# A change to a kernel

A Trainium2 kernel in raw Bass. Each change is traced through the code before it is run; then its result is given, and at the end why.

## The inputs

From the reference program:

~~~python
D_MODEL = 1024
BATCH = 1
SEQ = 1024
DEPTH = 1
HEAD_DIM = 64
N_SWA_HEADS = 8
N_SWA_KV = 2
WINDOW = 128
BLOCK = 128
N_DSA_HEADS = 4
N_IDX_HEADS = 4
IDX_DIM = 64
TOPK_MAX = 256
N_MEM_HEADS = 4
MEM_LEN = 256
N_BRANCH = 3
D_FF = 4 * D_MODEL
ROPE_THETA = 10000.0
EPS = 1e-6
SWA_WIDTH = N_SWA_HEADS * HEAD_DIM
SWA_KV_WIDTH = N_SWA_KV * HEAD_DIM
DSA_WIDTH = N_DSA_HEADS * HEAD_DIM
MEM_WIDTH = N_MEM_HEADS * HEAD_DIM
IN_SPLITS = (SWA_WIDTH, SWA_KV_WIDTH, SWA_KV_WIDTH,
             DSA_WIDTH, HEAD_DIM, HEAD_DIM,
             N_IDX_HEADS * IDX_DIM, IDX_DIM, N_IDX_HEADS,
             MEM_WIDTH, N_BRANCH * D_MODEL)
D_IN = sum(IN_SPLITS)
D_MIX = D_MODEL
D_MLSTM = D_MIX // 2
D_POOL = D_MIX - D_MLSTM
N_MLSTM_HEADS = 4
HEAD_DIM_2 = D_MLSTM // N_MLSTM_HEADS
POOL_WINDOWS = (2, 4, 8, 16)
N_POOL_GROUPS = len(POOL_WINDOWS)
POOL_GROUP_DIM = D_POOL // N_POOL_GROUPS
N_DIRS = 2
N_GATE_COLS = N_DIRS * 2 * N_MLSTM_HEADS
D_FF_2 = 4 * D_MODEL
CHUNK = 128
def setup_inputs(seed=0):
    out = dict(first_inputs(seed))
    for name, value in second_inputs(seed + 1).items():
        if name != "x":
            out[name + "_2"] = value
    return out
def setup_inputs(seed=0):
    import zlib
    import numpy as np
    out = dict(_drawn_inputs(seed))
    spreads = {}
    factors = {'g_mix': 5.251,
     'b_gate': 8.0,
     'sinks': 33.816,
     'g_mem': 8.0,
     'g_mlp': 2.777,
     'b_igate_2': 41.58,
     'g_head_2': 5.01}
    for name, (base, spread) in spreads.items():
        noise = np.random.default_rng([zlib.crc32(name.encode()), seed]).standard_normal(out[name].shape)
        drawn = base * np.exp(spread * noise) if base else spread * noise
        out[name] = __import__('jax').numpy.asarray(drawn.astype(out[name].dtype))
    for name, factor in factors.items():
        out[name] = (out[name] * factor).astype(out[name].dtype)
    return out
~~~

## The kernel

This version passes the check below. Parts that the changes do not touch are left out, as marked.

~~~python
import numpy as np
import concourse.bass as bass
from concourse import mybir
from collections import namedtuple
from contextlib import ExitStack
def build(nc, a, out):
    f32, f32r, i32 = mybir.dt.float32, mybir.dt.float32r, mybir.dt.int32
    ALU = mybir.AluOpType
    ACT = mybir.ActivationFunctionType
    AX = mybir.AxisListType
    ds = bass.ds
    P = 128
    S, D = 1024, 1024
    NT = S // P
    HALF = 512
# ... lines 16 to 31 left out
    xr_d = [nc.dram_tensor(f"residual_scratch{k}", (P, NT, D), f32).ap() for k in range(2)]
# ... lines 33 to 39 left out
    with ctx:
        BASE = (nc.sbuf_base + 31) // 32 * 32
        def at(name, shape, dt, offset):
            return nc.alloc_sbuf_tensor_at(name, shape, dt, offset=BASE + offset)
        CH = 8 * 512 * 4
# ... lines 45 to 50 left out
        SLOT = 32768
        s0, s1, s2, s3 = [SLOT0 + i * SLOT for i in range(4)]
# ... lines 53 to 68 left out
        rst = misc("rst", [P, 3, 10])
# ... lines 70 to 86 left out
        one = misc("one", [P, 1])
# ... lines 88 to 93 left out
        rowv = misc("rowv", [P, D])
# ... lines 95 to 140 left out
        pd = [at(f"dsa_probs{i}", [P, D], f32, s2 + 4096 * i if i < 3 else s3 + 10240) for i in range(4)]
        ptd = [at(f"dsa_probsT{i}", [P, 512], f32, o) for i, o in enumerate(
# ... lines 143 to 150 stand in the diff
        lpart = at("local_part", [P, 8, 512], f32, s3)
# ... lines 152 to 159 stand in the diff
        wt = [at(f"wsum{i}", [P, 4, P], f32, 2 * CH + 28672 + 2048 * i) for i in range(2)]
        ru = [at("unit_raw0", [P, 8, 256], f32, RAW0), at("unit_raw1", [P, 8, 256], f32, 0)]
        hq = {p: (at(f"hq{p}_hi", [P, 4, HALF], f32r, o), at(f"hq{p}_lo", [P, 4, HALF], f32r, o + 8192))
              for p, o in ((1, s2), (2, s2 + 16384), (3, s3), (6, s3 + 16384), (5, s1), (7, s1 + 16384), (4, s0))}
        ft = [at(f"hfull{i}", [P, 4, HALF], f32, 8192 * i) for i in range(4)]
        stg = [at("hidden0", [P, 8, HALF], f32, 8192), at("hidden1", [P, 8, HALF], f32, s0 + 16384)]
# ... lines 166 to 178 stand in the diff
        PADDED = S + 16
        up = at("up", [P, PADDED], f32, s1 + 16544)
# ... lines 181 to 207 left out
        bank = [ctx.enter_context(nc.psum_tensor(f"bank{i}", [P, 512], f32)) for i in range(8)]
# ... lines 209 to 217 left out
        n_ss, n_v, n_sq, n_xn, n_tr, n_hi, n_lo = [sem("norm_" + n) for n in
# ... lines 219 to 230 left out
        d_sc, d_s, d_mx, d_ex, d_p, d_tr, d_pt, d_pv, d_oh, d_ol = [sem("dsa_" + n) for n in
            ("sc", "s", "mx", "ex", "p", "tr", "pt", "pv", "oh", "ol")]
        sel_done, sel_neg = sem("sel_done"), sem("sel_neg")
        ada_in, ada_s, ada_mm, ada_e, ada_ok = [sem("ada_in0"), sem("ada_in1")], sem("ada_sum"), sem("ada_mm"), sem("ada_e"), sem("ada_ok")
        o_in = sem("o_in")
        row_in, x_gain, x_kept = sem("row_in"), sem("x_gain"), sem("x_kept")
        n_mod = sem("norm_mod")
# ... lines 238 to 258 left out
        Late = namedtuple("Late", "sem base")
        u_in, ho_c, ho_s = [Late(xs_in[0], 80), Late(xs_in[1], 48)], [Late(s, 384) for s in g_out], [Late(s, 64) for s in st_in]
        a_in = [Late(la_in[0], 48), Late(la_in[1], 48), Late(la_in[2], 32), Late(o_in, 128)]
        b_in = [Late(s, 48) for s in x_in]
        xr_out, xr_in = Late(vec_in, 192), Late(mem_in, 16)
        w_s, wq_hi, wq_lo, made, c_add, c_rl, c_sq = [Late(s, 24) for s in (at_sc, at_s, at_mx, at_ex, at_pv, at_oh, at_ol)]
        sn = [Late(s, 24) for s in (at_p, at_tr, at_pt)]
# ... lines 266 to 272 stand in the diff
        def wide(w, row, tiles=4):
            return [w[row + (p // 2) * P:row + (p // 2 + 1) * P, (p % 2) * 512:(p % 2 + 1) * 512]
                    for p in range(2 * tiles)]
        C_PS, C_PD, C_OUT, C_FF = 11, 12, 13, 15
        GG, GP, GO = 28, 76, 124
# ... lines 278 to 285 left out
        C_V, C_G, C_O, C_U, C_K, C_QH, C_OUT2 = 15, 16, 17, 18, 19, 20, 21
        GV, GG2, GOO, GU, GQ, GO2 = 140, 148, 152, 160, 176, 184
        NU = 16
# ... lines 289 to 295 stand in the diff
        WAT = {v: i + 1 for i, v in enumerate(SPLIT)}
        H_READY = {1: 4, 2: 8, 5: 10, 6: 12, 7: 14, 4: 16, 3: 18}
# ... lines 298 to 301 left out
        STEPS = [(p, v) for p in ORDER2 for v in range(8)]
        NS = len(STEPS)
        STEP = {x: i for i, x in enumerate(STEPS)}
        CHAIN_X = (1, 6, 7, 4)
        TARGET = {1: (0, 0), 2: (0, 0), 5: (1, 1), 6: (0, 1), 3: (0, 1), 7: (1, 1), 4: (1, 0)}
        SUMMED = {5: 0, 6: 8, 7: 16, 4: 24}
# ... lines 308 to 313 stand in the diff
            return s - 4 if s < 50 else s - 2
# ... lines 315 to 324 left out
        def b_source(s):
            p, v = STEPS[s]
            if p in (1, 5, 6, 4):
                return chain_b[:, 2 * v:2 * v + 2, :]
            if p == 3:
                return kept_b[v // 4][:, 2 * (v % 4):2 * (v % 4) + 2, :]
            return b_raw[raw_slot(s)][:, :, :]
        def sum_bank(p, j):
            return bank[(0 if p in CHAIN_X else 4) + j]
# ... lines 334 to 342 left out
        def _(sp):
# ... lines 344 to 419 left out
            def hidden_out(k, u, sums):
# ... lines 421 to 426 left out
                sp.dma_start(hid_d[k][t0:t1, u // 2, :, u % 2, :].rearrange("i p t -> p i t"), stg[q][:, t0:t1, :])\
                    .then_inc((ho_s if sums else ho_c)[q].sem, 16)
            def ff_loads(k, raw_after, x0, win, wout):
                units = win.rearrange("(k p) (u f) -> u p k f", p=P, f=256)
                rows = wout.rearrange("(v e g p) n -> v g p e n", e=2, g=2, p=P)
# ... lines 432 to 434 left out
                unit(0)
# ... lines 436 to 442 stand in the diff
                        hidden_out(k, u - 1, False)
                    if u + 2 < NU:
                        sp.wait_ge(wq_lo.sem, wq_lo.base + NP * k + WAT[3, u])
# ... lines 446 to 448 left out
                def a_load(s):
                    p, v = STEPS[s]
                    if s == 0:
                        sp.wait_ge(wq_lo.sem, wq_lo.base + NP * (k + 1))
                    for q in range(2):
                        sp.wait_ge(ho_c[q].sem, ho_c[q].base + 16 * (8 * k + v + 1))
                        sp.wait_ge(ho_s[q].sem, ho_s[q].base + 16 * (8 * k + v + 1))
                    if s >= 4:
                        sp.wait_ge(a_lo.sem, a_lo.base + NS * k + raw_before(s) + 1)
                    sp.dma_start(a_raw[raw_slot(s)][:, :, :], hid_d[k][A_TILE[p], v]).then_inc(a_in[s % 4].sem, 16)
                def b_load(s):
# ... lines 460 to 462 left out
                    if s in (0, 4):
                        sp.wait_ge(made.sem, made.base + NP * k + AT[1 if s == 0 else 2, NU - 1])
                    if s == 8:
                        sp.wait_ge(c_add.sem, c_add.base + 48 * (k + 1))
                    if s in (10, 24):
                        sp.wait_ge(made.sem, made.base + NP * (k + 1))
                    if s >= 4:
                        sp.wait_ge(b_lo.sem, b_lo.base + NS * k + raw_before(s) + 1)
                    o = chain_b[:, 2 * v:2 * v + 2, :] if p == 1 else \
                        kept_b[v // 4][:, 2 * (v % 4):2 * (v % 4) + 2, :] if p == 6 else b_raw[raw_slot(s)][:, :, :]
                    n = 512 if p in (5, 6, 7) else 0
# ... lines 474 to 495 stand in the diff
            for t in range(NT):
                sp.wait_ge(x_gain, t + 1)
                sp.dma_start(x1_d[:, t, :], xs[:, t, :]).then_inc(x_kept, 16)
# ... lines 499 to 549 left out
        def _(pool):
# ... lines 551 to 576 left out
            def store(u):
                kind, b, g = UNITS[u]
                row = 2 * g * P if kind == "swa" else 6 * P
# ... lines 580 to 604 left out
            def split_lo(c, par):
                for p in range(8):
                    pool.wait_ge(w_hi, 8 * c + p + 1)
                    nc.gpsimd.tensor_tensor(W[par][1][:, p, :], raw[:, p % NRAW, :], W[par][0][:, p, :].bitcast(f32),
                                            ALU.subtract).then_inc(w_lo, 1)
# ... lines 610 to 625 left out
            def row(dst, src):
                pool.dma_start(dst[:, :], src.broadcast_to([P, D])).then_inc(row_in, 16)
# ... lines 628 to 683 left out
            def ff_b_sums(k):
                for p in (5, 6, 7, 4):
                    for v in range(8):
# ... lines 687 to 690 left out
                        pool.wait_ge(b_in[s % 4].sem, b_in[s % 4].base + 16 * (B_COUNT[52 + s % 4] * k + B_COUNT[s]))
                        if p != 7:
# ... lines 693 to 699 stand in the diff
                for k in (16, 40):
# ... lines 701 to 715 left out
            pool.wait_ge(x_gain, 8)
# ... lines 717 to 746 left out
            pool.wait_ge(y_sq, 32)
# ... lines 748 to 756 stand in the diff
            def split_hi(c, par, used, pieces=range(8)):
                for p in pieces:
                    act.wait_ge(w_in[p % NRAW], 16 * (2 * c + p // NRAW + 1))
                    if p == 0 and used is not None:
                        act.wait_ge(group_done, used)
                    n = WIDTH.get(c, 512) if isinstance(c, int) else 512
                    A_(W[par][0][:, p, 0:n], raw[:, p % NRAW, 0:n], ACT.Copy).then_inc(w_hi, 1)
            def norm_sums(src, tiles, base, first, n0):
                for j, t in enumerate(tiles):
                    if n0 + j:
                        act.wait_ge(n_ss, n0 + j)
# ... lines 768 to 770 left out
            def norm_hi(n0, groups):
                for n, (dst, gain, w) in enumerate(groups):
                    act.wait_ge(n_tr, n0 + n + 1)
# ... lines 774 to 938 left out
            def unit_hi(k, p, u):
                if p in (1, 2, 4):
                    act.wait_ge(u_in[u % 2].sem, u_in[u % 2].base + 16 * (8 * k + u // 2 + 1))
                else:
                    act.wait_ge(w_s.sem, w_s.base + 64 * k + 4 * u + SUM_AT[p])
                if u:
                    act.wait_ge(made.sem, made.base + NP * k + AT[p, u - 1])
                A_(wq[p][0][:, :, :], unit_operand(p, u), ACT.Copy).then_inc(wq_hi.sem, 1)
# ... lines 947 to 952 left out
            def row_sum(j, t, junk):
                act.wait_ge(n_ss, 10 + 4 * j + t % 4)
                A_(junk[:, :], xs[:, t, :], ACT.Square, accum_out=ss[:, t:t + 1]).then_inc(n_ss, 1)
            def roots(j, h):
                act.wait_ge(n_v, 3 + j)
                A_(rst[:, 0, 4 * h:4 * h + 4], rst[:, 1, 4 * h:4 * h + 4], ACT.Sqrt).then_inc(n_sq, 1)
            def stats(j, h, junk, ready):
                for t in range(4 * h, 4 * h + 4):
                    act.wait_ge(*ready(t))
                    row_sum(j, t, junk)
# ... lines 963 to 972 stand in the diff
                    act.wait_ge(f_tr.sem, f_tr.base + 16 * k + n + 1)
                    o, x = ft[2 * (n // 8) + i // 4][:, kk, :], XB[n % 4][:, :]
# ... lines 975 to 979 left out
                for n in range(8):
                    full(n)
                    act.wait_ge(h_f.sem, h_f.base + 16 * k + n + 1)
                    A_(hq[1 + n // 4][0][:, n % 4, :], ft[n // 4][:, n % 4, :], ACT.Copy).then_inc(h_hi.sem, 1)
# ... lines 984 to 996 left out
            def part_kept(k, u, i):
# ... lines 998 to 1003 left out
                A_(snap_of(u, i), bank[u % 2][:, :], ACT.Copy).then_inc(sn[i].sem, 1)
            def squared(k, u, i):
                x = stage_of(u)[:, i, :]
                if i == T_A12:
                    act.wait_ge(made.sem, made.base + NP * k + AT[4, u])
                    if u >= 2:
                        act.wait_ge(ho_c[(u + 1) % 2].sem, ho_c[(u + 1) % 2].base + 16 * (8 * k + u // 2))
# ... lines 1011 to 1017 left out
                A_(x, x, ACT.Relu).then_inc(f_r.sem, 1)
                act.wait_ge(f_r.sem, f_r.base + c)
                A_(x, x, ACT.Square).then_inc(c_sq.sem, 1)
# ... lines 1021 to 1028 stand in the diff
                        part_kept(k, u, 1)
                    elif p == 7:
                        part_kept(k, u, 2)
                    elif p == 4:
# ... lines 1033 to 1076 stand in the diff
                    A_(x, x, ACT.Identity, scale=amod[:, a0 + k:a0 + k + 1], bias=modc[:, b0 + k:b0 + k + 1])\
# ... lines 1078 to 1092 stand in the diff
            split_hi(C_O, 1, GG2)
            act.wait_ge(x_kept, 16 * 8)
            for n in range(4):
                act.wait_ge(group_done, GG2 + n + 1)
                A_(grow[:, 256 * n:256 * n + 256], bank[n][0:16, 0:256], ACT.Copy).then_inc(group_free, 1)
# ... lines 1098 to 1193 left out
            for n in range(8):
                act.wait_ge(y_v2, n + 1)
                A_(yT[n // 4][0][:, n % 4, :], yv[:, n % 2, :], ACT.Copy).then_inc(y_hi, 1)
            first_unit_hi(1, GO2 + 8)
# ... lines 1198 to 1203 stand in the diff
            count = [0]
            def link(ins):
                count[0] += 1
                ins.then_inc(chain, 1)
                dve.wait_ge(chain, count[0])
            def split_lo(c, par, pieces=range(8)):
                for p in pieces:
                    n = WIDTH.get(c, 512) if isinstance(c, int) else 512
                    dve.wait_ge(w_hi, 8 * c + p + 1)
                    tt(W[par][1][:, p, 0:n], raw[:, p % NRAW, 0:n], W[par][0][:, p, 0:n].bitcast(f32),
                       ALU.subtract).then_inc(w_lo, 1)
# ... lines 1215 to 1522 left out
            def half_rstd(j, h):
                dve.wait_ge(n_ss, 10 + 4 * j + 4)
                norm_rstd(4 * h, 4 * h + 4, 2 + j)
# ... lines 1526 to 1528 left out
            def unit_lo(k, p, u):
                dve.wait_ge(wq_hi.sem, wq_hi.base + NP * k + WAT[p, u])
                tt(wq[p][1][:, :, :], unit_operand(p, u), wq[p][0][:, :, :].bitcast(f32), ALU.subtract).then_inc(wq_lo.sem, 1)
# ... lines 1532 to 1535 left out
            for c in range(2):
# ... lines 1537 to 1540 left out
                for t in range(NT):
# ... lines 1542 to 1549 left out
                    if c == 1:
                        dve.wait_ge(group_free, g + 1)
                        dve.sem_inc(x_add, 1)
# ... lines 1553 to 1557 left out
            def hidden_added(k, u, i):
                x, q = stage_of(u)[:, i, :], 16 * k + u + 1
                p, b, j = {T_A11: (2, 2, 0), T_A22: (7, 3, 2), T_A21: (3, 3, 1)}[i]
                dve.wait_ge(made.sem, made.base + NP * k + AT[p, u])
                dve.wait_ge(sn[j].sem, sn[j].base + q)
                if u >= 2:
                    dve.wait_ge(h_s.sem, h_s.base + 64 * k + 4 * u - 4)
                    if i != T_A21:
# ... lines 1566 to 1575 stand in the diff
                    l = tsc(adac[:, :], x, cact[:, 0:1], None, ALU.mult)
                else:
                    l = stt(adac[:, :], x, cact[:, kk:kk + 1], adac[:, :], ALU.mult, ALU.add)
                l.then_inc(ada_s, 1)
                dve.wait_ge(ada_s, r + 1)
            def ff_setup(k):
                def low(p, i, n, j, w):
                    dve.wait_ge(h_hi.sem, h_hi.base + 18 * k + n + 1)
                    tt(hq[p][1][:, j:j + w, :], ft[i][:, j:j + w, :], hq[p][0][:, j:j + w, :].bitcast(f32), ALU.subtract)\
                        .then_inc(h_lo.sem, 1)
                for n in range(8):
                    low(1 + n // 4, n // 4, n, n % 4, 1)
                dve.wait_ge(h_lo.sem, h_lo.base + 18 * k + 8)
# ... lines 1589 to 1597 left out
                for r in range(2):
                    j = slice(2 * r, 2 * r + 2)
                    tt(ft[0][:, j, :], ft[3][:, j, :], ft[0][:, j, :], ALU.subtract).then_inc(ht_d.sem, 1)
# ... lines 1601 to 1608 left out
            def sum_ready(k, o, j):
                if j < 3:
                    dve.wait_ge(bk_done.sem, bk_done.base + 21 * k + 3 * o + j + 1)
                else:
                    dve.wait_ge(st_done.sem, st_done.base + NS * k + 8 * o + 8)
# ... lines 1614 to 1627 stand in the diff
                    if p == 2 and u:
                        hidden_added(k, u, T_A11)
                    elif p == 7:
                        hidden_added(k, u, T_A22)
# ... lines 1632 to 1711 stand in the diff
                    l = nc.vector.tensor_copy(gsel[:, 2 * i + d, 4 * d:4 * d + 4], ident[0:16, 8 * d + 4 * i:8 * d + 4 * i + 4])
# ... lines 1713 to 1856 left out
            for c in range(2):
                if c == 1:
                    first_unit_lo(1)
                for t in range(NT):
# ... lines 1861 to 1865 left out
                    tt(b, b, rowv[:, 512 * c:512 * c + 512], ALU.mult).then_inc(gt_x, 1)
# ... lines 1867 to 1869 left out
                    dve.sem_inc(group_free, 1)
                    if c == 1 and t == 5:
                        half_rstd(6, 0)
# ... lines 1873 to 1890 stand in the diff
            def product(out, pairs):
# ... lines 1892 to 1897 left out
            def group(g, b, width, pairs, rows=P):
                if not (isinstance(g, int) and g < 4):
                    pe.wait_ge(group_free, g - 3)
                product(bank[b][0:rows, 0:width], pairs).then_inc(group_done, 1)
            def chunk_ready(c):
                pe.wait_ge(w_lo, 8 * (c + 1))
            def transposes(n0, groups, first):
                for n, tiles in enumerate(groups):
                    if n0 + n >= 4:
                        pe.wait_ge(n_lo, n0 + n - 3)
                    if first(n):
                        pe.wait_ge(*first(n))
                    for j, src in enumerate(tiles):
                        l = nc.tensor.transpose(XB[(n0 + n) % 4][:, j * P:(j + 1) * P], src, ident[:, :])
                    l.then_inc(n_tr, 1)
# ... lines 1913 to 2001 left out
            def memory_queries(u):
                n, k0 = u // 4, 2 * (u % 4)
# ... lines 2004 to 2152 left out
            for c in range(2):
                par = (C_OUT + c) % 2
                chunk_ready(C_OUT + c)
                for t in range(NT):
                    if c == 0 and t % 4 == 0:
# ... lines 2158 to 2172 stand in the diff
                    if n % 8 == 0:
                        pe.wait_ge(n_xn, x0 + n // 2 + 4)
# ... lines 2175 to 2183 left out
                for m, (p, u) in enumerate(SEQ):
                    if u == 0:
                        pe.wait_ge(h_lo.sem, h_lo.base + 18 * k + H_READY[p])
                    pe.wait_ge(wq_lo.sem, wq_lo.base + NP * k + WAT[p, u])
# ... lines 2188 to 2198 left out
                    for q in range(4):
                        mm(o, lh[:, q, :], rh[:, q, :], start=(fresh and q == 0), stop=False, skip_group_check=True)
# ... lines 2201 to 2208 stand in the diff
                    pe.wait_ge(b_lo.sem, b_lo.base + NS * k + s + 1)
                    if s == 8 and k == 0:
                        pe.wait_ge(ada_ok, 1)
                    fresh = p in (1, 2, 5)
                    for e in range(2):
                        for j in range(4):
                            if s == 0 and e == 0 and j in (1, 3):
                                if j == 1:
# ... lines 2217 to 2222 stand in the diff
                            end = v == 7 and e == 1
                            mm(o, ra_hi[r][:, e, js], rb_hi[r][:, e, :], start=(fresh and v == 0 and e == 0), stop=False, skip_group_check=True)
                            mm(o, ra_hi[r][:, e, js], rb_lo[r][:, e, :], start=False, stop=False, skip_group_check=True)
                            l = mm(o, ra_lo[r][:, e, js], rb_hi[r][:, e, :], start=False, stop=end, skip_group_check=True)
                            if end and j < 3:
# ... lines 2228 to 2234 stand in the diff
                for n in range(8):
                    f, h = n // 2, n % 2
# ... lines 2237 to 2239 left out
            def by_token(c, g0, width, act_, second_half=None):
                par = c % 2
                chunk_ready(c)
                for t in range(NT):
                    if t == 4 and second_half:
                        second_half()
# ... lines 2246 to 2252 stand in the diff
                group(GG2 + n, n, 256, [((W[0][0][:, k, 0:P], W[0][1][:, k, 0:P]),
                                         (h2[n // 2][0][:, k, q], h2[n // 2][1][:, k, q])) for k in range(8)])
# ... lines 2255 to 2379 left out
~~~

## The check

Each version is built for the chip and then run in the instruction-level simulator with its race detector on. The run must end, and the outputs must be finite and agree with the reference within bounds. A version can fail by a data race, a semaphore race, a deadlock, NaN or inf, wrong values, a read of memory that it has not written, or a refusal by the build. The simulator fills memory that was never written with NaN and refuses most reads of bytes that still belong to an earlier tile.

## Change 1, to the kernel above

~~~diff
--- before.py
+++ after.py
@@ -143,8 +143,8 @@
             (s3, s3 + 2048, s3 + 14336, s3 + 16384, mcur[0] - 4096, mcur[0] - 2048))]
         oT = [act_pair("oT0", s0), act_pair("oT1", s1)]
         ROW0 = mcur[0] - 4096
-        adab = [at(f"ada{i}", [P, 2, 256], f32, ROW0 + 2048 * i) for i in range(2)]
-        adac = at("ada_sum", [P, 256], f32, ROW0 - 1024)
+        adab = [at(f"ada{i}", [P, 512], f32, ROW0 + 2048 * i) for i in range(2)]
+        adac = at("ada_sum", [P, 512], f32, 30720)
         mT = [act_pair("mT0", s2), act_pair("mT1", s3)]
         stage = [at(f"stage{i}", [P, 3, 512], f32, t3 + 6144 * i) for i in range(2)]
         late = at("stage_late", [P, 6, 512], f32, s0 + 20480)
@@ -152,8 +152,8 @@
         xs = at("xs", [P, NT, D], f32, s0)
         xn = at("xn", [P, NT, D], f32, s1)
         junk1 = at("junk1", [P, D], f32, s1 + 28672)
-        junk2 = [at("junk2_first", [P, D], f32, s3), at("junk2_second", [P, D], f32, 2 * CH + 4096)]
-        rowf = at("last_gain", [P, D], f32, 2 * CH)
+        junk2 = [at("junk2_first", [P, D], f32, s3), at("junk2_second", [P, D], f32, 2 * CH + 24576)]
+        rowf = at("last_gain", [P, D], f32, 2 * CH + 28672)
         h2 = [act_pair("h2_0", s2), act_pair("h2_1", s3)]
         wq = {p: (at(f"wq{p}_hi", [P, 4, P], f32r, 2 * CH + 4096 * (p - 1)),
                   at(f"wq{p}_lo", [P, 4, P], f32r, 2 * CH + 4096 * (p - 1) + 2048)) for p in range(1, 8)}
@@ -166,13 +166,13 @@
         snap = [at(f"part{i}", [P, HALF], f32, 24576 + 2048 * i) for i in range(3)]
         chain_b = at("chain_b", [P, 16, HALF], f32, s2)
         kept_b = [at("kept_b0", [P, 8, HALF], f32, s3), at("kept_b1", [P, 8, HALF], f32, 8192)]
+        gained_sum = [at(f"gained_sum{j}", [P, HALF], f32, 40960 + 2048 * j) for j in range(4)]
         RING = (s3 + 16384, s1, s1 + 16384)
         ra_hi, ra_lo, rb_hi, rb_lo = [[at(f"ring_{n}{i}", [P, 2, HALF], f32r, o + 4096 * j) for i, o in enumerate(RING)]
                                       for j, n in enumerate(("a_hi", "a_lo", "b_hi", "b_lo"))]
         a_raw = [at(f"a_raw{i}", [P, 2, HALF], f32, o) for i, o in enumerate((0, 4096, RAW0, RAW0 + 4096))]
         b_raw = [at(f"b_raw{i}", [P, 2, HALF], f32, 24576 + 4096 * i) for i in range(4)]
         xq = at("xn_first", [P, 4, D], f32, 8192)
-        xres = [at("residual0", [P, 4, D], f32, 8192), at("residual1", [P, 4, D], f32, s3)]
         qhT = at("qhT", [P, 4, S], f32, s0)
         khT = at("khT", [P, 4, S], f32, s0 + 16384)
         vx = at("vx", [P, NT, 4, P + 1], f32, s1)
@@ -266,7 +266,7 @@
         h_s, f_tr, h_f, h_hi, h_lo, ht_d, ht_p = [Late(s, 24) for s in (r_ab, r_q, r_tr, r_ev, is_sc, is_r, is_s)]
         a_hi, a_lo, b_hi, b_lo, b_s = [Late(s, 32) for s in (tk_cand, tk_sign, d_s, d_ex, d_p)]
         st_done, bk_done = Late(d_tr, 48), Late(d_pt, 48)
-        ev, x_fin, f_r = Late(d_sc, 16), Late(d_mx, 16), Late(d_pv, 16)
+        ev, f_r = Late(d_sc, 16), Late(d_pv, 16)
         w1 = a["w_in"][0]
         def kpieces(w, col, width):
             return [w[k * P:(k + 1) * P, col:col + width] for k in range(8)]
@@ -289,7 +289,8 @@
         SEQ = [(1, 0)]
         for u in range(NU):
             following = [(1, u + 1)] if u + 1 < NU else []
-            SEQ += [(2, u), (6, u), (5, u), (7, u)] + ([(4, u), (3, u)] + following if u == 0 else following + [(4, u), (3, u)])
+            SEQ += [(2, u)] + ([(5, u), (6, u)] if u == 0 else [(6, u), (5, u)]) + [(7, u)]
+            SEQ += [(4, u), (3, u)] + following if u == 0 else following + [(4, u), (3, u)]
         AT = {v: i + 1 for i, v in enumerate(SEQ)}
         NP = len(SEQ)
         SPLIT = [v for v in SEQ if v[1] == 0] + [(p, u + 1) for p, u in SEQ if u + 1 < NU]
@@ -308,6 +309,15 @@
         B_COUNT = {}
         for s, (p, v) in enumerate(STEPS):
             B_COUNT[s] = B_COUNT.get(s - 4, 0) + (0 if p == 3 else 1)
+        ADA_AT = (0, 1, 1, 1, 2, 1, 1, 1)
+        ADA_OPS = {}
+        for m in range(8, 104):
+            n, j = (m - 8) // 8, m % 8
+            ADA_OPS[m] = [8 * n + sum(ADA_AT[:j]) + i for i in range(ADA_AT[j])]
+        def unit_split_at(p, u):
+            if u:
+                return (p,)
+            return {1: (), 2: (), 5: (), 6: (), 7: (1, 2, 5, 6, 7)}.get(p, (p,))
         def raw_slot(s):
             return s % 4 if s < 48 else s % 2
         def raw_before(s):
@@ -436,7 +446,8 @@
                 for t in range(NT):
                     sp.wait_ge(x_add, x0 + t + 1)
                     sp.dma_start(xr_d[k][:, t, :], xs[:, t, :]).then_inc(xr_out.sem, 16)
-                sp.wait_ge(h_lo.sem, h_lo.base + 18 * k + 18)
+                sp.wait_ge(h_lo.sem, h_lo.base + 18 * k + 12)
+                sp.wait_ge(ht_p.sem, ht_p.base + 4 * k + 4)
                 unit(1)
                 for u in range(NU):
                     if u:
@@ -474,22 +485,18 @@
                     g = 1 if p in (2, 6, 4) else 0
                     sp.dma_start(o, rows[v, g][:, :, n:n + 512]).then_inc(b_in[s % 4].sem, 16)
                 for s in range(NS):
-                    if s == 4:
+                    if s == 6:
                         hidden_out(k, NU - 1, False)
                         hidden_out(k, NU - 1, True)
-                        if k == 0:
-                            sp.wait_ge(made.sem, made.base + NP)
-                            sp.wait_ge(ho_c[1].sem, ho_c[1].base + 16 * 8)
-                            sp.wait_ge(ho_s[1].sem, ho_s[1].base + 16 * 8)
-                            sp.dma_start(xs[:, 0:4, :], xr_d[k][:, 0:4, :]).then_inc(xr_in.sem, 16)
-                            sp.dma_start(xs[:, 4:8, :], xr_d[k][:, 4:8, :]).then_inc(xr_in.sem, 16)
                     a_load(s)
                     b_load(s)
-                    if s == 49 and k:
-                        sp.wait_ge(b_lo.sem, b_lo.base + NS + 48)
-                        for h in range(2):
-                            sp.dma_start(xres[h][:, :, :], xr_d[k][:, 4 * h:4 * h + 4, :])\
-                                .then_inc(xr_in.sem, 16)
+                    if 3 <= s < 11:
+                        if s == 3:
+                            sp.wait_ge(made.sem, made.base + NP * (k + 1))
+                        elif s == 7:
+                            sp.wait_ge(ho_c[1].sem, ho_c[1].base + 16 * 8 * (k + 1))
+                            sp.wait_ge(ho_s[1].sem, ho_s[1].base + 16 * 8 * (k + 1))
+                        sp.dma_start(xs[:, s - 3, :], xr_d[k][:, s - 3, :]).then_inc(xr_in.sem, 16)
             ff_loads(0, C_OUT + 2, 0, a["w_mlp_in"][0], a["w_mlp_out"][0])
             win2 = a["w_in_2"][0]
             load_chunk(C_V, kpieces(win2, 1024, 512))
@@ -693,7 +700,7 @@
                             pool.wait_ge(b_lo.sem, b_lo.base + NS * k + STEP[{5: 1, 6: 5, 4: 6}[p], v] + 1)
                         nc.gpsimd.tensor_tensor(o, x, y, ALU.subtract).then_inc(b_s.sem, 1)
             ff_sums(0)
-            pool.wait_ge(ada_s, 192)
+            pool.wait_ge(ada_s, 96)
             row(rowv, a["g_final"].rearrange("(o n) -> o n", o=1))
             pool.wait_ge(ada_ok, 1)
             with nc.allow_non_contiguous_dma(reason="two rows of the modulation, from columns"):
@@ -748,9 +755,10 @@
             pool.wait_ge(mod_out, 32)
             row(rowv, mod_row(2))
             ff_sums(1)
+            pool.wait_ge(made.sem, made.base + NP * 2)
+            pool.wait_ge(row_in, 16 * 3)
+            row(rowf, a["g_final_2"].rearrange("(o n) -> o n", o=1))
             ff_b_sums(1)
-            pool.wait_ge(x_fin.sem, x_fin.base + 1)
-            row(rowf, a["g_final_2"].rearrange("(o n) -> o n", o=1))
         @block.scalar
         def _(act):
             A_ = nc.scalar.activation
@@ -963,10 +971,10 @@
                 roots(j, h)
             def ada_load(q):
                 if q >= 2:
-                    act.wait_ge(ada_s, 2 * q - 2)
-                n, kk = q // 4, 2 * (q % 4)
-                act.dma_start(adab[q % 2][:, :, :], a["w_ada_2"][0].rearrange("(k p) n -> p k n", p=P)
-                              [:, kk:kk + 2, n * 256:(n + 1) * 256]).then_inc(ada_in[q % 2], 16)
+                    act.wait_ge(ada_s, q - 1)
+                n, kk = q // 8, q % 8
+                act.dma_start(adab[q % 2][:, :], a["w_ada_2"][0][kk * P:(kk + 1) * P, n * 512:(n + 1) * 512])\
+                    .then_inc(ada_in[q % 2], 16)
             def ff_setup(k):
                 def full(n):
                     i, kk = n % 8, n % 4
@@ -1021,8 +1029,13 @@
             def ff(k):
                 if k == 0:
                     ada_load(0)
+                    ada_load(1)
                 ff_setup(k)
                 for m, (p, u) in enumerate(SEQ):
+                    if k == 0:
+                        for r in ADA_OPS.get(m - 1, ()):
+                            if r + 2 < 96:
+                                ada_load(r + 2)
                     if p == 1 and u:
                         part_kept(k, u, 0)
                     elif p == 6:
@@ -1033,44 +1046,49 @@
                         if u in (0, NU - 1):
                             squared(k, u, T_A22)
                         squared(k, u, T_A12)
-                    if k == 0 and m < 95:
-                        ada_load(m + 1)
                     if u + 1 < NU:
-                        unit_hi(k, p, u + 1)
+                        for p_ in unit_split_at(p, u):
+                            unit_hi(k, p_, u + 1)
                     if p == 6:
                         squared(k, u, T_A11)
                     elif p == 1 and u >= 2:
                         squared(k, u - 1, T_A22)
                     elif p == 2 and u:
                         squared(k, u - 1, T_A21)
+                    if u == NU - 1 and p in (7, 4):
+                        step_hi(k, 0 if p == 7 else 1)
                 squared(k, NU - 1, T_A21)
-                for s, (p, v) in enumerate(STEPS):
-                    if s < 3:
-                        act.wait_ge(made.sem, made.base + NP * k + AT[(6, 5, 7)[s], NU - 1])
-                    else:
-                        act.wait_ge(st_done.sem, st_done.base + NS * k + s - 2)
-                    act.wait_ge(a_in[s % 4].sem, a_in[s % 4].base + 16 * (14 * k + s // 4 + 1))
-                    A_(ra_hi[s % 3][:, :, :], a_raw[raw_slot(s)][:, :, :], ACT.Copy).then_inc(a_hi.sem, 1)
-                    if p in SUMMED:
-                        act.wait_ge(b_s.sem, b_s.base + 32 * k + SUMMED[p] + v + 1)
-                    else:
-                        act.wait_ge(b_in[s % 4].sem, b_in[s % 4].base + 16 * (B_COUNT[52 + s % 4] * k + B_COUNT[s]))
-                    A_(rb_hi[s % 3][:, :, :], b_source(s), ACT.Copy).then_inc(b_hi.sem, 1)
-                    if s >= 49 and s < 53 and not k:
-                        if s == 49:
-                            act.wait_ge(b_lo.sem, b_lo.base + 48)
-                            act.wait_ge(ev.sem, ev.base + 20)
-                        row_sum(2, s - 49, junk2[0])
-                        if s == 52:
-                            roots(2, 0)
-                if k:
-                    stats(8, 0, junk2[1], lambda t: (x_fin.sem, x_fin.base + t + 1))
-                    stats(9, 1, junk2[1], lambda t: (x_fin.sem, x_fin.base + t + 1))
+                for s in range(2, NS):
+                    step_hi(k, s)
+                    if 42 <= s < 46:
+                        if s == 42:
+                            act.wait_ge(ev.sem, ev.base + 28 * k + 20)
+                        row_sum(8 if k else 2, s - 42, junk2[1])
+                        if s == 45:
+                            roots(8 if k else 2, 0)
+                    if 48 <= s < 52 and not k:
+                        act.wait_ge(x_gain, s - 47)
+                        row_sum(3, s - 48, junk2[0])
+                        if s == 51:
+                            roots(3, 0)
+            def step_hi(k, s):
+                p, v = STEPS[s]
+                if s < 3:
+                    act.wait_ge(made.sem, made.base + NP * k + AT[(6, 5, 7)[s], NU - 1])
+                else:
+                    act.wait_ge(st_done.sem, st_done.base + NS * k + s - 2)
+                act.wait_ge(a_in[s % 4].sem, a_in[s % 4].base + 16 * (14 * k + s // 4 + 1))
+                A_(ra_hi[s % 3][:, :, :], a_raw[raw_slot(s)][:, :, :], ACT.Copy).then_inc(a_hi.sem, 1)
+                if p in SUMMED:
+                    act.wait_ge(b_s.sem, b_s.base + 32 * k + SUMMED[p] + v + 1)
+                else:
+                    act.wait_ge(b_in[s % 4].sem, b_in[s % 4].base + 16 * (B_COUNT[52 + s % 4] * k + B_COUNT[s]))
+                A_(rb_hi[s % 3][:, :, :], b_source(s), ACT.Copy).then_inc(b_hi.sem, 1)
             for h in range(2):
                 stats(h, h, junk1, lambda t: (x_add, 1 + t))
             ff(0)
-            def norm_mod_hi(n0, m0, a0, b0, half):
-                for n in range(8 * half, 8 * half + 8):
+            def norm_mod_hi(n0, m0, a0, b0, tiles):
+                for n in tiles:
                     h, k = n // 8, n % 8
                     x = XB[(n0 + n) % 4][:, :]
                     act.wait_ge(n_tr, n0 + n + 1)
@@ -1078,15 +1096,17 @@
                         .then_inc(n_mod, 1)
                     act.wait_ge(n_mod, m0 + n + 1)
                     A_(h2[h][0][:, k, :], x, ACT.Copy).then_inc(n_hi, 1)
-            stats(3, 0, junk2[0], lambda t: (x_gain, t + 1))
+            act.wait_ge(b_lo.sem, b_lo.base + NS)
+            norm_mod_hi(24, 0, 0, 0, range(4))
+            split_hi(C_V, 1, GO + 16, range(4))
+            norm_mod_hi(24, 0, 0, 0, range(4, 8))
+            split_hi(C_V, 1, GO + 16, range(4, 8))
             stats(4, 1, junk2[0], lambda t: (ev.sem, ev.base + 21 + t))
-            split_hi(C_V, 1, GO + 16)
-            norm_mod_hi(24, 0, 0, 0, 0)
             stats(5, 1, junk2[0], lambda t: (x_gain, t + 1))
             qscale = float(np.float32(P ** -0.5))
             for n in range(8):
                 if n == 4:
-                    norm_mod_hi(24, 0, 0, 0, 1)
+                    norm_mod_hi(24, 0, 0, 0, range(8, 16))
                     split_hi(C_G, 0, GV)
                 act.wait_ge(group_done, GV + n + 1)
                 A_(vx[:, n, :, 0:P], bank[n % 4][:, :].rearrange("p (h e) -> p h e", e=P), ACT.Copy).then_inc(group_free, 1)
@@ -1198,6 +1218,10 @@
             for h in range(2):
                 stats(6 + h, h, junk1, lambda t: (x_add, 16 + 1 + t))
             ff(1)
+            stats(9, 1, junk2[1], lambda t: (ev.sem, ev.base + 28 + 21 + t))
+            act.wait_ge(ada_ok, 2)
+            for t in range(4, 8):
+                A_(xs[:, t, :], xs[:, t, :], ACT.Copy, scale=rst[:, 0, t:t + 1]).then_inc(n_mod, 1)
         @block.vector
         def _(dve):
             tt, tsc, stt = nc.vector.tensor_tensor, nc.vector.tensor_scalar, nc.vector.scalar_tensor_tensor
@@ -1566,10 +1590,9 @@
                         dve.wait_ge(ho_c[(u + 1) % 2].sem, ho_c[(u + 1) % 2].base + 16 * (8 * k + u // 2))
                 tt(x, bank[b][:, :], snap_of(u, j), ALU.add).then_inc(c_add.sem, 1)
             def modulation(r):
-                n, kk, q = r // 8, r % 8, r // 2
-                x = adab[q % 2][:, kk % 2, :]
-                if kk % 2 == 0:
-                    dve.wait_ge(ada_in[q % 2], 16 * (q // 2 + 1))
+                n, kk = r // 8, r % 8
+                x = adab[r % 2][:, :]
+                dve.wait_ge(ada_in[r % 2], 16 * (r // 2 + 1))
                 if kk == 0:
                     if n:
                         dve.wait_ge(ada_mm, n)
@@ -1614,14 +1637,14 @@
             def evict(k, o, j):
                 p = ORDER2[o]
                 h, n = TARGET[p]
-                x = xs[:, 4 * h + j, 512 * n:512 * n + 512]
+                x, b = xs[:, 4 * h + j, 512 * n:512 * n + 512], sum_bank(p, j)[:, :]
                 sum_ready(k, o, j)
-                if p in (2, 3, 7) or not k:
-                    if o:
-                        dve.wait_ge(ev.sem, ev.base + 28 * k + 4 * o - 4 + j + 1)
-                    tt(x, x, sum_bank(p, j)[:, :], ALU.add).then_inc(ev.sem, 1)
-                else:
-                    nc.vector.tensor_copy(x, sum_bank(p, j)[:, :]).then_inc(ev.sem, 1)
+                if k:
+                    link(tt(gained_sum[j][:, :], b, rowv[:, 512 * n:512 * n + 512], ALU.mult))
+                    b = gained_sum[j][:, :]
+                if o:
+                    dve.wait_ge(ev.sem, ev.base + 28 * k + 4 * o - 4 + j + 1)
+                tt(x, x, b, ALU.add).then_inc(ev.sem, 1)
             def ff(k, beside):
                 ff_setup(k)
                 for m, (p, u) in enumerate(SEQ):
@@ -1632,80 +1655,76 @@
                     elif p == 3:
                         hidden_added(k, u, T_A21)
                     if u + 1 < NU:
-                        unit_lo(k, p, u + 1)
-                    if k == 0 and m < 96:
-                        modulation(2 * m)
-                        modulation(2 * m + 1)
+                        for p_ in unit_split_at(p, u):
+                            unit_lo(k, p_, u + 1)
+                    if k == 0:
+                        for r in ADA_OPS.get(m, ()):
+                            modulation(r)
+                    if u == NU - 1 and p in (7, 4):
+                        step_lo(k, 0 if p == 7 else 1)
                 if k == 0:
-                    dve.wait_ge(ada_mm, 24)
+                    dve.wait_ge(ada_mm, 12)
                     tt(modc[:, :], bank[4][:, 0:48], cols[:, c_ada:c_ada + 48], ALU.add).then_inc(ada_ok, 1)
                     dve.wait_ge(ada_ok, 1)
                     for i, (g, sc) in enumerate(((c_gmix2, 8), (c_gffn2, 32))):
                         link(tsc(amod[:, 8 * i:8 * i + 8], modc[:, sc:sc + 8], 1.0, None, ALU.add))
                         link(tt(amod[:, 8 * i:8 * i + 8], amod[:, 8 * i:8 * i + 8], cols[:, g:g + 8], ALU.mult))
-                for s, (p, v) in enumerate(STEPS):
-                    r = s % 3
-                    dve.wait_ge(a_hi.sem, a_hi.base + NS * k + s + 1)
-                    tt(ra_lo[r][:, :, :], a_raw[raw_slot(s)][:, :, :], ra_hi[r][:, :, :].bitcast(f32), ALU.subtract)\
-                        .then_inc(a_lo.sem, 1)
-                    dve.wait_ge(b_hi.sem, b_hi.base + NS * k + s + 1)
-                    tt(rb_lo[r][:, :, :], b_source(s), rb_hi[r][:, :, :].bitcast(f32), ALU.subtract).then_inc(b_lo.sem, 1)
-                    if s >= 8 and v == 1:
-                        if s == 9 and not k:
-                            dve.wait_ge(xr_in.sem, xr_in.base + 32)
+                for s in range(2, NS):
+                    step_lo(k, s)
+                    if s >= 8 and s % 8 == 1:
+                        if s in (9, 25):
+                            dve.wait_ge(xr_in.sem, xr_in.base + 128 * k + (64 if s == 9 else 128))
+                        if s == 9 and k:
+                            dve.wait_ge(row_in, 16 * 3)
                         for j in range(4):
                             evict(k, s // 8 - 1, j)
-                    if s >= 50:
-                        beside(s)
+                    beside(s)
+            def step_lo(k, s):
+                r = s % 3
+                dve.wait_ge(a_hi.sem, a_hi.base + NS * k + s + 1)
+                tt(ra_lo[r][:, :, :], a_raw[raw_slot(s)][:, :, :], ra_hi[r][:, :, :].bitcast(f32), ALU.subtract)\
+                    .then_inc(a_lo.sem, 1)
+                dve.wait_ge(b_hi.sem, b_hi.base + NS * k + s + 1)
+                tt(rb_lo[r][:, :, :], b_source(s), rb_hi[r][:, :, :].bitcast(f32), ALU.subtract).then_inc(b_lo.sem, 1)
             def norm_first_half(s):
-                if s == 52:
+                if s == 45:
                     half_rstd(2, 0)
                     dve.wait_ge(row_in, 16)
-                for t in {53: (0,), 54: (1, 2), 55: (3,)}.get(s, ()):
-                    gained(t, 0, rowv)
-            def scaled(x, y, res, fin):
-                link(tt(x, y, rowv[:, 0:512] if fin == 2 else rowv[:, 512:1024] if fin == 1 else rowv[:, :], ALU.mult))
-                l = tt(x, x, res, ALU.add)
-                if fin == 1:
-                    link(l)
-                else:
-                    l.then_inc(x_fin.sem, 1)
-            def residual_first_half(s):
-                n = s - 50
-                if n == 0:
-                    dve.wait_ge(xr_in.sem, xr_in.base + 64)
-                    dve.wait_ge(row_in, 16 * 3)
-                    dve.wait_ge(ev.sem, ev.base + 28 + 24)
-                if n < 4:
-                    scaled(xs[:, n, :], xs[:, n, :], xres[0][:, n, :], 0)
-                else:
-                    for t in (2 * (n - 4), 2 * (n - 4) + 1):
-                        x = xs[:, 4 + t, 512:1024]
-                        scaled(x, x, xres[1][:, t, 512:1024], 1)
+                if s in (46, 47, 48, 50):
+                    gained({46: 0, 47: 1, 48: 2, 50: 3}[s], 0, rowv)
+                if s == 51:
+                    half_rstd(3, 0)
+                for t in {52: (0, 1), 53: (2, 3)}.get(s, ()):
+                    tsc(xq[:, t, :], xs[:, t, :], rst[:, 0, t:t + 1], None, ALU.mult).then_inc(n_xn, 1)
+            def last_first_half(s):
+                if s == 45:
+                    half_rstd(8, 0)
+                    dve.wait_ge(row_in, 16 * 4)
+                if s in (46, 47, 48, 50):
+                    gained({46: 0, 47: 1, 48: 2, 50: 3}[s], 8, rowf)
             def gained(t, g0, gain):
                 link(tsc(xs[:, t, :], xs[:, t, :], rst[:, 0, t:t + 1], None, ALU.mult))
                 tt(xs[:, t, :], xs[:, t, :], gain[:, :], ALU.mult).then_inc(x_gain, 1)
                 dve.wait_ge(x_gain, g0 + t + 1)
-            ff(0, norm_first_half)
-            for j in range(4):
-                evict(0, 6, j)
-            def norm_mod_lo(n0, half):
-                for n in range(8 * half, 8 * half + 8):
+            def norm_mod_lo(n0, tiles):
+                for n in tiles:
                     h, k = n // 8, n % 8
                     dve.wait_ge(n_hi, n0 + n + 1)
                     tt(h2[h][1][:, k, :], XB[(n0 + n) % 4][:, :], h2[h][0][:, k, :].bitcast(f32), ALU.subtract)\
                         .then_inc(n_lo, 1)
-            half_rstd(3, 0)
-            for t in range(4):
-                tsc(xq[:, t, :], xs[:, t, :], rst[:, 0, t:t + 1], None, ALU.mult).then_inc(n_xn, 1)
+            ff(0, norm_first_half)
+            norm_mod_lo(24, range(4))
+            split_lo(C_V, 1, range(4))
+            norm_mod_lo(24, range(4, 8))
+            for j in range(4):
+                evict(0, 6, j)
+            split_lo(C_V, 1, range(4, 8))
             half_rstd(4, 1)
-            split_lo(C_V, 1)
-            norm_mod_lo(24, 0)
             for t in range(4, 8):
                 gained(t, 0, rowv)
             half_rstd(5, 1)
             half_rows(1)
-            norm_mod_lo(24, 1)
+            norm_mod_lo(24, range(8, 16))
             link(nc.vector.memset(gsel[:, :, :], 0.0))
             for i in range(2):
                 for d in range(2):
@@ -1873,18 +1892,14 @@
                         half_rows(0)
             half_rstd(7, 1)
             half_rows(1)
-            ff(1, residual_first_half)
+            ff(1, last_first_half)
             for j in range(4):
-                x = xs[:, 4 + j, 0:512]
-                sum_ready(1, 6, j)
-                scaled(x, sum_bank(4, j)[:, :], xres[1][:, j, 0:512], 2)
-            half_rstd(8, 0)
-            dve.wait_ge(row_in, 16 * 4)
-            for t in range(4):
-                gained(t, 8, rowf)
+                evict(1, 6, j)
             half_rstd(9, 1)
+            dve.sem_inc(ada_ok, 1)
             for t in range(4, 8):
-                gained(t, 8, rowf)
+                dve.wait_ge(n_mod, 16 + t - 3)
+                tt(xs[:, t, :], xs[:, t, :], rowf[:, :], ALU.mult).then_inc(x_gain, 1)
         @block.tensor
         def _(pe):
             mm = nc.tensor.matmul
@@ -2158,15 +2173,17 @@
                         pe.wait_ge(st_lo, 8 * (t // 4 + 1))
                     g = GO + 8 * c + t
                     group(g, g % 4, 512, [(tok(mT, k, t), (W[par][0][:, k, :], W[par][1][:, k, :])) for k in range(8)])
-            def norm_transposes(n0, x0, h):
-                rows = xn[:, 4:8] if h else xq[:, 0:4]
-                transposes(n0 + 8 * h, [[rows[:, j, k * P:(k + 1) * P] for j in range(4)] for k in range(8)],
-                           lambda n: (n_xn, x0 + 4 * (h + 1)) if n == 0 else None)
-                pe.wait_ge(n_lo, n0 + 8 * h + 8)
+            def second_half_transposes():
+                transposes(32, [[xn[:, 4 + j, k * P:(k + 1) * P] for j in range(4)] for k in range(8)],
+                           lambda n: (n_xn, 26) if n == 0 else None)
+                pe.wait_ge(n_lo, 40)
+            def first_half_transposes(k0):
+                transposes(24 + k0, [[xq[:, j, k * P:(k + 1) * P] for j in range(4)] for k in range(k0, k0 + 4)],
+                           lambda n: (n_xn, 22) if n == 0 else None)
             def modulation(n):
                 pe.wait_ge(ada_s, 8 * n + 8)
-                for e in range(2):
-                    l = mm(bank[4][:, 2 * n + e:2 * n + e + 1], adac[:, e * P:(e + 1) * P], one[:, :], start=True, stop=True)
+                for e in range(4):
+                    l = mm(bank[4][:, 4 * n + e:4 * n + e + 1], adac[:, e * P:(e + 1) * P], one[:, :], start=True, stop=True)
                 l.then_inc(ada_mm, 1)
             def ff(k, x0, g1):
                 for n in range(16):
@@ -2201,8 +2218,8 @@
                         mm(o, lh[:, q, :], rl[:, q, :], start=False, stop=False, skip_group_check=True)
                         l = mm(o, ll[:, q, :], rh[:, q, :], start=False, stop=(q == 3), skip_group_check=True)
                     l.then_inc(made.sem, 1)
-                    if k == 0 and m % 4 == 0 and 4 <= m <= 96:
-                        modulation(m // 4 - 1)
+                    if k == 0 and m % 8 == 1 and m >= 17:
+                        modulation((m - 17) // 8)
                 for s, (p, v) in enumerate(STEPS):
                     oi, r = s // 8, s % 3
                     pe.wait_ge(a_lo.sem, a_lo.base + NS * k + s + 1)
@@ -2217,6 +2234,8 @@
                                     pe.wait_ge(c_rl.sem, c_rl.base + 16 * (k + 1))
                                 else:
                                     pe.wait_ge(c_add.sem, c_add.base + 48 * (k + 1))
+                            if k == 0 and s >= 54 and j == 0 and e == s - 54:
+                                first_half_transposes(4 * e)
                             if v == 0 and e == 0 and oi >= 2:
                                 pe.wait_ge(ev.sem, ev.base + 28 * k + 4 * {5: 1, 6: 0, 3: 2, 7: 3, 4: 5}[p] + j + 1)
                             o, js = sum_bank(p, j)[:, :], slice(j * P, (j + 1) * P)
@@ -2228,7 +2247,7 @@
                                 l.then_inc(bk_done.sem, 1)
                     l.then_inc(st_done.sem, 1)
             ff(0, 10, GO + 16)
-            norm_transposes(24, 18, 0)
+            pe.wait_ge(n_lo, 32)
             def transposed(c, g0, behind=lambda n: None):
                 par = c % 2
                 chunk_ready(c)
@@ -2246,7 +2265,7 @@
                     group(g0 + t, t % 4, width, [(tok(act_, k, t), (W[par][0][:, k, 0:width], W[par][1][:, k, 0:width]))
                                                  for k in range(8)])
             pe.wait_ge(ev.sem, ev.base + 28)
-            by_token(C_V, GV, 512, h2, lambda: norm_transposes(24, 18, 1))
+            by_token(C_V, GV, 512, h2, second_half_transposes)
             chunk_ready(C_G)
             for n in range(4):
                 q = slice((n % 2) * 256, (n % 2) * 256 + 256)
~~~

### Trace

1. Hunks in order.
 - adab becomes two [P,512] buffers with the same 2048 bytes each. adac becomes [P,512] at 30720.
 - junk2[1] moves to 57344 and rowf to 61440 (CH is 16384). gained_sum is new at 40960..49152. xres and x_fin go.
 - SEQ swaps 5 and 6 for u=0. ADA_OPS and unit_split_at are new.
 - SP: unit(1) waits h_lo 12 and ht_p 4. The last hidden_out moves to s=6. The residual reload becomes eight one-row DMAs at s=3..10 on xr_in.
 - Pool: the ada_s target is 96, and the rowf load is earlier.
 - ACT: ada_load, split batches, step_hi 0 and 1 pulled forward, row_sum inside the steps, norm_mod_hi by tiles, a scaling tail.
 - DVE: modulation, evict with gained_sum, step_lo, beside functions, a new tail.
 - PE: modulation in 12 groups, first-half transposes inside steps 54 and 55.

2. SEQ and splits. For u=0 the order is 1,2,5,6,7,4,3,(1,1). P5 before P6: hidden_added adds bank 3 for T_A22 after 7 and for T_A21 after 3, while part_kept copies bank[u%2]. The two products sit in different banks, so the swap keeps the sums. Unit 1 is split in one batch 1,2,5,6,7 at (7,0), then 4, then 3. SPLIT lists (p,u+1) in the same order, so WAT agrees. unit_hi(7,1) waits made AT[7,0], which needs nothing of unit 1. No cycle appears in the printed lines. The banks' first waits are left out.

3. unit(1) writes bytes 0..8192, which is ft[0]. Could a split still read ft[0] after h_lo 12? `tt(ft[0]..., ft[3]..., ft[0]...)` makes the operand of product 6, ready at H_READY[6]=12. Later readers would be Pool sums, covered by ht_p 4. The remaining lines are left out; nothing printed contradicts it.

4. Modulation. NP=112. ADA_AT sums to 8, so m=8..103 carries r=0..95. ADA_OPS[9]=[0], [12]=[3,4], [103]=[95]. ACT issues load r+2 at index m+1, after `wait_ge(ada_s, q - 1)`. Load 4 follows r=2 (m=11) and is issued at ACT index 12, as DVE index 12 needs. PE modulation(0) runs after product 17 and waits ada_s 8, reached at DVE index 15. modulation(11) is at m=105. DVE r=8 at m=17 waits ada_mm 1, issued right after product 17. No cycle. Columns 4n+e cover 0..47, and the final wait is ada_mm 12.

5. adac at 30720..32768 overlaps ft[3] and b_raw[1]. ft[3] is last used in setup, before m=8. The first b_raw[1] load is s=9, behind the s=8 wait for c_add 48. Its last addition follows product (3,15), which PE issues after modulation(11), and TensorE matmuls complete in program order. snap ends at 30720. This overlap closes.

6. Early steps. step_hi(0) writes ring 0 at s3+16384 (hq6) after made AT[6,15]; step 1 writes s1 (hq5) after AT[5,15]. a_load(4) waits a_lo 1 and a_load(5) waits a_lo 2, from steps 0 and 1, which run inside the unit loop. hidden_out of unit 15 then comes at s=6, before a_load(7) needs it. No deadlock.

7. The residual reload. Rows 0..3 go out at s=3..6 after made NP*(k+1), which frees hq4 at s0. Rows 4..7 go out at s=7..10 after ho_c[1] and ho_s[1], which free stg[1]. The bytes are free.
 The reader is DVE: `dve.wait_ge(xr_in.sem, xr_in.base + 128 * k + (64 if s == 9 else 128))`. All eight DMAs do `.then_inc(xr_in.sem, 16)`. For k=0, 64 above base should mean rows 0..3. Is row 4's DMA held until that count is reached? At s=7 SP waits only ho_c[0], ho_c[1], ho_s[0], ho_s[1] and the a_lo/b_lo values inside a_load(7) and b_load(7), which come from steps up to 3. None is caused by xr_in, and no xr_in wait stands on SP. By DVE step 9, rows later than 3 may be in flight.
 The Trainium skill's DMA page says a DMA's increments arrive from engines that finish independently, and two DMAs in flight on one semaphore let the later one's increments fill the earlier one's count. So on the count alone 48 + 10 of row 3 + 6 of row 4 could meet 64 while row 3 is incomplete. By the same page, completion is not FIFO per issuing engine, so not on SP's queue either.

8. Could another wait cover row 3 before its use? evict(0,0,3) does `tt(x, x, b, ALU.add)` on xs[:,3,0:512] after sum_ready only, which concerns PE. No other wait on xr_in covers row 3 before s=25. The second wait, 128 above base at s=25, covers all eight DMAs and is sound. k=1 repeats the first form with 128+64. The removed code waited for both of its DMAs together (32). By contrast the new rowf load has `pool.wait_ge(row_in, 16 * 3)` before the fourth DMA, so its count is safe.

9. Evictions. h=0 rows are complete after p=3 (ev 20, at s=41); ACT waits ev 20 at s=42. Later targets 5, 7 and 4 have h=1 only, so scaling rows 0..3 is safe. junk2[0] on kept_b0 at s=48 follows b_s 25, hence all sums of p=7. xq is written at s=52. gained_sum at 40960 lies above b_raw's end at 40960, and link orders its read.

10. Transposes. s=54 waits n_xn 22, produced in DVE's beside 52 and 53. s=55 needs n_lo 25..28. ACT gives n_hi after b_lo 56, and DVE gives n_lo after step_lo(55), before evict(0,6). It then proceeds without a cycle.

11. Tail. rowf overlaps wt, but made NP*2 precedes its load. ACT's Copy takes a [P,1] scale, a permitted pointer operand. The n_mod count of 16 comes from 16 visible modulated tiles. The lines of norm_rstd, which half_rstd calls, are left out.

12. Ranking: the fault met first is likely the wait for xr_in 64 at DVE step 9 in the first pass, which on the count alone increments of rows 4..7 could satisfy. If nothing else orders them, it is a missing order on the semaphore whatever the timing, and a stale read of row 3 would follow from it. The forecast is a semaphore race. The remaining doubt is whether the detector credits same-queue DMAs with order.

Verdict before the run: it fails with a semaphore race (chance of passing: 23 in 100).

### Result

The version passed the check. It also gave the right result on a Trainium2 chip.

## Why change 1 passed

A near version failed with a data race:

~~~text
RaceCondition: Single-core race (core 0)
WRITE(junk2_second_173) without proper synchronization with prior op WRITE(b_raw3_242) that updates x_in3 to 192, but this WRITE only waited on x_in3 >= 176. The prior op is SDMA packets on HWDGE queue of SP (qSPDynamicHW) engines 0,1,2,3,4,5,6,7,8,9,10,11,12,13,14,15 (#320 on engine 0).
Prior Instruction I-1121 :  SP DMACopy wait:S[dsa_ex]>=72 out=[dt.float32@b_raw3_242_set:[[1024, 128], [512, 2], [1, 512]]] in=[dt.float32@in_w_mlp_out_set+1573376:[[1024, 128], [262144, 2], [1, 512]]] queue=qSPDynamicHW mode=Copy oob_is_err=True cce_op=AluOpType.bypass single_packet=False ant_dge_precooked=True  update:S[x_in3]+=16
[cut]
~~~

From that version to this one (the hunks that bear on the fault; 4 others are left out):

~~~diff
--- before.py
+++ after.py
@@ -153,6 +153,6 @@
         xn = at("xn", [P, NT, D], f32, s1)
         junk1 = at("junk1", [P, D], f32, s1 + 28672)
-        junk2 = [at("junk2_first", [P, D], f32, s3), at("junk2_second", [P, D], f32, 2 * CH + 4096)]
-        rowf = at("last_gain", [P, D], f32, 2 * CH)
+        junk2 = [at("junk2_first", [P, D], f32, s3), at("junk2_second", [P, D], f32, 2 * CH + 24576)]
+        rowf = at("last_gain", [P, D], f32, 2 * CH + 28672)
         h2 = [act_pair("h2_0", s2), act_pair("h2_1", s3)]
         wq = {p: (at(f"wq{p}_hi", [P, 4, P], f32r, 2 * CH + 4096 * (p - 1)),
~~~

Two addresses decide this. `junk2[1]` sits at `2 * CH + 24576`, bytes 57344 to 61440, over `wq[7]`, whose last product is finished by then. `b_raw[3]` occupies 36864 to 40960.

The near version had `2 * CH + 4096`, exactly `b_raw[3]`. Its message fits. `dsa_ex>=72` is `b_lo` base 32 plus 40, the wait of `b_load(43)` at k=0. `x_in3` reaches 192 = 48 + 16*9, while ScalarE had waited only for 176 = 48 + 16*8. ScalarE's `row_sum` at s=42, after `ev` 20, scribbles `junk2[1]` while that load may be in flight. The rule comes from the message: an engine's write to bytes that an SP DMA wrote earlier needs a wait covering that DMA. `rowf` likewise moved, from `b_raw[2]` to the `wt` bytes, after `made` NP*2.

The suspected `xr_in` wait passes the checker, likely because DVE reaches it only after ScalarE has waited for the full count of `a_load(9)`, which SP issued on the same queue after rows 0 to 5. The DMA page warns that later DMAs' partial increments can fill the count, but also says that each engine's increment lands only after that engine's earlier writes. Row 3 is issued at s=6 and used after step 9, which comes behind the wait for `a_load(9)`. One correct run does not prove that order.

The trace in hindsight. Steps 7 and 8 decided the forecast. They read `64 if s == 9 else 128` against the DMA page, but missed that step 9 first waits for `a_load(9)`, issued after rows 0 to 5; step 12 named a doubt about same-queue order and still gave 23.

Step 9 never compared the moved `junk2[1]` with `b_raw[3]`. Adding 57344 against 24576 + 4096*3 would have closed the real risk.

Step 9 also passed over `gained_sum` lightly. `fresh = p in (1, 2, 5)` means products 6, 7, 4 and 3 add onto banks already evicted, so the scaled sum must not go back into the bank; the separate buffer keeps it out. Its bytes 40960 to 49152 lie over `wq[3]` and `wq[4]`, free once all products are made. The step noted only the edge with `b_raw`. It also listed product 5 among the later targets. The second `xr_in` wait at s=25, which first needs the h=1 rows, belongs to the eviction of product 5, so only 7 and 4 come after `ev` 20. The conclusion about rows 0 to 3 still holds.

To carry over. When scratch use moves into a loop that streams loads, compare its bytes with every ring slot in flight at that step. Treat a wait for only part of the total of several DMAs in flight together on one semaphore as a hazard by the DMA page, unless the waiting engine already knows the counted DMAs complete, as here through `a_load(9)`.
